# A change to a kernel

A Trainium2 kernel in raw Bass. Each change is traced through the code before it is run; then its result is given, and at the end why.

## The inputs

From the reference program:

~~~python
D_MODEL = 1024
BATCH = 1
SEQ = 512
DEPTH = 1
MEM_LEN = 256
ATT_HEADS = 16
ATT_KV_HEADS = 4
ATT_HEAD_DIM = 64
WINDOW = 128
HG_HEADS = 8
HG_DK = 128
HG_DV = D_MODEL // HG_HEADS
HG_CHUNK = 64
X_HEADS = 4
X_HEAD_DIM = D_MODEL // X_HEADS
N_GROUPS = 4
EXPERTS_PER_GROUP = 8
N_EXPERTS = N_GROUPS * EXPERTS_PER_GROUP
TOP_K = 2
EXPERT_FF = 512
EPS = 1e-6
NEG_BIG = -1e30
F_FLOOR = 1e-30
ATT_Q = ATT_HEADS * ATT_HEAD_DIM
ATT_KV = ATT_KV_HEADS * ATT_HEAD_DIM
HG_K = HG_HEADS * HG_DK
HG_V = HG_HEADS * HG_DV
IN_WIDTHS = (ATT_Q, ATT_KV, ATT_KV, HG_K, HG_K, HG_V, HG_V, D_MODEL, D_MODEL)
P_IN = ATT_Q + 2 * ATT_KV + 2 * HG_K + 2 * HG_V + 2 * D_MODEL
kernel_name = "hybrid_swa_sink_hgrn2_gated_merge_hier_moe"
_drawn_inputs = setup_inputs
def setup_inputs(seed: int = 0) -> dict:
    key = jax.random.key(seed)
    ks = jax.random.split(key, 20)
    n = jax.random.normal
    D = D_MODEL
    return {
        "x": n(ks[0], (BATCH, SEQ, D), jnp.float32),
        "mem": n(ks[1], (BATCH, MEM_LEN, D), jnp.float32),
        "mix_norm": 1.0 + 0.05 * n(ks[2], (DEPTH, D), jnp.float32),
        "w_in": n(ks[3], (DEPTH, D, P_IN), jnp.float32) * D ** -0.5,
        "b_in": 0.02 * n(ks[4], (DEPTH, P_IN), jnp.float32),
        "attn_sinks": 0.5 * n(ks[5], (DEPTH, ATT_HEADS), jnp.float32),
        "hg_lb_logits": 0.5 * n(ks[6], (DEPTH, HG_K), jnp.float32),
        "hg_out_norm": 1.0 + 0.05 * n(ks[7], (DEPTH, HG_DV), jnp.float32),
        "w_out": n(ks[8], (DEPTH, D, D), jnp.float32) * D ** -0.5,
        "cross_norm": 1.0 + 0.05 * n(ks[9], (DEPTH, D), jnp.float32),
        "mem_norm": 1.0 + 0.05 * n(ks[10], (D,), jnp.float32),
        "w_cq": n(ks[11], (DEPTH, D, D), jnp.float32) * D ** -0.5,
        "w_ckv": n(ks[12], (DEPTH, D, 2 * D), jnp.float32) * D ** -0.5,
        "w_co": n(ks[13], (DEPTH, D, D), jnp.float32) * D ** -0.5,
        "ffn_norm": 1.0 + 0.05 * n(ks[14], (DEPTH, D), jnp.float32),
        "w_router": n(ks[15], (DEPTH, D, N_GROUPS + N_EXPERTS), jnp.float32) * D ** -0.5,
        "b_router": 0.01 * n(ks[16], (DEPTH, N_GROUPS + N_EXPERTS), jnp.float32),
        "w_gate_up": n(ks[17], (DEPTH, N_EXPERTS, D, 2 * EXPERT_FF), jnp.float32) * D ** -0.5,
        "w_down": n(ks[18], (DEPTH, N_EXPERTS, EXPERT_FF, D), jnp.float32) * EXPERT_FF ** -0.5,
        "final_norm": 1.0 + 0.05 * n(ks[19], (D,), jnp.float32),
    }
def setup_inputs(seed=0):
    import zlib
    import numpy as np
    out = dict(_drawn_inputs(seed))
    spreads = {}
    factors = {'attn_sinks': 8.0,
     'cross_norm': 3.005,
     'mem_norm': 2.872,
     'ffn_norm': 2.717,
     'b_router': 6.891}
    for name, (base, spread) in spreads.items():
        noise = np.random.default_rng([zlib.crc32(name.encode()), seed]).standard_normal(out[name].shape)
        drawn = base * np.exp(spread * noise) if base else spread * noise
        out[name] = __import__('jax').numpy.asarray(drawn.astype(out[name].dtype))
    for name, factor in factors.items():
        out[name] = (out[name] * factor).astype(out[name].dtype)
    return out
~~~

## The kernel

This version passes the check below. Parts that the changes do not touch are left out, as marked.

~~~python
import numpy as np
import concourse.bass as bass
from concourse import mybir
from concourse.alu_op_type import AluOpType as ALU
from contextlib import ExitStack
F32 = mybir.dt.float32
I32 = mybir.dt.int32
U32 = mybir.dt.uint32
ACT = mybir.ActivationFunctionType
AX = mybir.AxisListType
P = 128
SEQ, D, MEM = 512, 1024, 256
NT, MT, KC = SEQ // P, MEM // P, D // P
HEADS, KVH, HD = 16, 4, 64
NJ = 8
XH, XD = 4, 256
NG, EPG, NE, FF = 4, 8, 32, 512
EPS, NEG, FLOOR, BIG = 1e-6, -1e30, 1e-30, 1e38
LN_CUT = 2.0 ** -60
ATT_SCALE, X_SCALE = HD ** -0.5, XD ** -0.5
C_QA, C_KA, C_VA, C_QH, C_FH, C_IH, C_OG, C_GA, C_GH = 0, 1024, 1280, 1536, 2560, 3584, 4608, 5632, 6656
LN_EXP_SET = "natural_log_exp_and_others"
SLOTS = 64
NB = 7
WB = 3
LEVELS = 7
class Steps:
    def __init__(self, eng, sem, turn=0, per=0):
        self.eng, self.sem, self.base, self.per, self.n = eng, sem, turn * per, per, 0
    def did(self, ins):
        self.n += 1
        ins.then_inc(self.sem, 1)
    def sync(self):
        self.eng.wait_ge(self.sem, self.base + self.n)
    def link(self, ins):
        self.did(ins)
        self.sync()
    def close(self):
        assert self.n == self.per, f"{self.n} steps in a turn, not {self.per}"
class Order:
    def __init__(self, eng):
        self.eng, self.last = eng, None
    def ended(self, sem, value):
        self.last = (sem, value)
    def wait(self):
        if self.last:
            self.eng.wait_ge(*self.last)
            self.last = None
def build_kernel(nc, x, mem, mix_norm, w_in, b_in, attn_sinks, hg_lb_logits, hg_out_norm, w_out, cross_norm,
                 mem_norm, w_cq, w_ckv, w_co, ffn_norm, w_router, b_router, w_gate_up, w_down, final_norm, out):
    with ExitStack() as whole:
        def sb(name, shape, dt=F32, ctx=whole):
            return ctx.enter_context(nc.sbuf_tensor(name, shape, dt))
        psum = [whole.enter_context(nc.psum_tensor(f"bank{i}", [P, 512], F32)) for i in range(8)]
        ident = sb("ident", [P, P])
        ones = sb("ones", [P, P])
        mean_d = sb("mean_d", [P, P])
# ... lines 58 to 77 left out
        weights_landed = {n: [whole.enter_context(nc.semaphore(f"{n}_landed{i}")) for i in range(WB)]
                          for n in ("gate_up_lo", "gate_up_hi", "down")}
        ring_landed = [whole.enter_context(nc.semaphore(f"ring_landed{q}")) for q in range(4)]
        x_kept = nc.dram_tensor("x_kept", (P, KC, SEQ), F32, kind="Internal").ap()
# ... lines 82 to 93 left out
        win_landed = [front_scope.enter_context(nc.semaphore(f"win_landed{i}")) for i in range(NB)]
# ... lines 95 to 102 left out
def memory_views(kv):
    return kv[:, 0:2].rearrange("p t d -> p (t d)").rearrange("p (k t) -> p k t", t=MEM), kv[:, 2:4]
def newton(dve, st, r, a, mean, eps):
    st.link(dve.tensor_tensor(a, r, r, ALU.mult))
    st.link(dve.scalar_tensor_tensor(a, mean, eps, a, ALU.add, ALU.mult))
    st.link(dve.tensor_scalar(a, a, -0.5, 1.5, ALU.mult, ALU.add))
    st.link(dve.tensor_tensor(r, r, a, ALU.mult))
def columns(w, n, first=0):
    return w[0].rearrange("(k p) f -> p k f", p=P)[:, :, first + n * P:first + (n + 1) * P]
def setup_phase(nc, psum, v):
    g = v
    with ExitStack() as ctx:
        def sb(name, shape, dt=F32):
            return ctx.enter_context(nc.sbuf_tensor(name, shape, dt))
        def sem(name):
            return ctx.enter_context(nc.semaphore(name))
        x_t = sb("x_first", [P, KC, SEQ])
        k_mem, mem_t, h_mix, ring = g["k_mem"], g["mem_t"], g["h_mix"], g["ring"]
        x_rows = g["x_rows"]
# ... lines 122 to 137 left out
        mm_done, evac = sem("block_mm"), sem("block_read")
        ident, ones = g["ident"], g["ones"]
        mem_cols, x_cols = slice(0, MT), slice(MT, MT + NT)
        block = ctx.enter_context(nc.Block())
        def row(a, b, t):
            return small_rows[a:b, :], t.rearrange("(k p) -> k p", p=P)
# ... lines 144 to 151 left out
        BLOCKS = KC + 4
        @block.sync
        def _(sp):
            def weights(n):
                src = columns(g["w_ckv"], n) if n < KC else columns(g["w_in"], n - KC, C_KA)
                if n >= 4:
                    sp.wait_ge(mm_done, n - 3)
                sp.dma_start(ring[:, n % 4], src).then_inc(g["ring_landed"][n % 4], 16)
# ... lines 160 to 164 left out
            sp.wait_ge(x_got, KC)
            sp.dma_start(g["x_kept"], x_t[:]).then_inc(x_spilled, 16)
            for q, c in enumerate((C_FH, C_QH, C_IH, C_QA, C_OG, C_GA, C_GH)):
                sp.dma_start(g["slot_at"][q], columns(g["w_in"], 0, c)).then_inc(g["win_landed"][q], 16)
            sp.wait_ge(x_spilled, 16)
        @block.scalar
        def _(act):
# ... lines 172 to 175 left out
            def root(rows, n, cols, before):
                for t in range(n):
                    if before + t:
                        act.wait_ge(squared, before + t)
                    c = cols.start + t
                    act.activation(squares[:], rows[:, t], ACT.Square, scale=D ** -0.5,
                                   accum_out=ss[:, c:c + 1]).then_inc(squared, 1)
                act.wait_ge(squared, before + n)
                act.activation(ln[:, cols], ss[:, cols], ACT.Ln, bias=g["eps"][:, 0:1]).then_inc(rooted, 1)
                act.wait_ge(rooted, 1 if before == 0 else 3)
                act.activation(r[:, cols], ln[:, cols], ACT.Exp, scale=-0.5).then_inc(rooted, 1)
# ... lines 187 to 192 left out
            for k in range(KC):
                act.wait_ge(tr_x, k + 1)
                act.activation(x_t[:, k], psum[4 + k % 2][:], ACT.Copy).then_inc(x_got, 1)
        @block.gpsimd
        def _(pool):
            st = Steps(pool, const)
            for t, c in ((ident, 0.0), (ones, 1.0), (g["mean_d"], 1.0 / D), (g["eps"], EPS), (g["tri"], 1.0),
                         (g["swa_mask"], 0.0), (g["level_mask"], 1.0), (g["chunk_keep"], 1.0)):
                st.did(pool.memset(t[:] if t is not g["chunk_keep"] else t, c))
            st.sync()
            st.did(pool.affine_select(out=ident[:], in_=ident[:], compare_op=ALU.not_equal, fill=1.0, base=0,
                                      pattern=[[-1, P]], channel_multiplier=1))
            st.did(pool.affine_select(out=g["tri"][:], in_=g["tri"][:], compare_op=ALU.is_gt, fill=0.0, base=0,
# ... lines 206 to 214 left out
            st.did(pool.iota(g["slot_row"][:], [[1, SLOTS]], base=0, channel_multiplier=0,
                             allow_small_or_imprecise_dtypes=True))
            st.did(pool.iota(g["pass_first"][:], [[0, NT], [SLOTS, SEQ // SLOTS - 1]], base=SLOTS,
                             channel_multiplier=0, allow_small_or_imprecise_dtypes=True))
            for l in range(LEVELS):
                h = 64 >> l
# ... lines 221 to 227 left out
        def _(pe):
            def weights_in(n):
                pe.wait_ge(g["ring_landed"][n % 4], 16 * (n // 4 + 1))
                if n >= 4:
                    pe.wait_ge(evac, n - 3)
            def memory_keys(n):
                weights_in(n)
                for k in range(KC):
                    mm = pe.matmul(psum[n % 4][:, 0:MEM], ring[:, n % 4, k], mem_t[:, k], start=(k == 0),
                                   stop=(k == KC - 1))
                mm.then_inc(mm_done, 1)
            def spread_rstd(tiles, value):
                pe.wait_ge(spread, value)
                for t in range(tiles):
                    mm = pe.matmul(psum[6][:, t * P:(t + 1) * P], ones[:], diag[:, t], start=True, stop=True)
                mm.then_inc(spread_mm, 1)
            pe.wait_ge(const, 9)
            pe.wait_ge(small_landed, 16 * n_small)
            pe.transpose(psum[7][:, 0:101], small_rows[:], ident[0:101, 0:101]).then_inc(cols_tr, 1)
            pe.wait_ge(mem_landed, 16)
            for k in range(KC):
                for t in range(MT):
                    c = k % 2 * MEM + t * P
                    mm = pe.transpose(psum[k // 2][:, c:c + P], mem_rows[:, t, k * P:(k + 1) * P], ident[:])
                mm.then_inc(tr_mem, 1)
            spread_rstd(MT, 1)
# ... lines 254 to 257 left out
            for k in range(KC):
                if k >= 2:
                    pe.wait_ge(x_got, k - 1)
                for t in range(NT):
                    mm = pe.transpose(psum[4 + k % 2][:, t * P:(t + 1) * P], x_rows[:, t, k * P:(k + 1) * P], ident[:])
                mm.then_inc(tr_x, 1)
            spread_rstd(NT, 2)
# ... lines 265 to 280 left out
        def _(dve):
# ... lines 282 to 285 left out
            def root(tiles, cols, first):
                dve.wait_ge(rooted, 2 if first == 0 else 4)
                newton(dve, st, r[:, cols], a[:, cols], ss[:, cols], g["eps"][:, 0:1])
                for t in range(tiles):
                    last = dve.tensor_scalar(diag[:, t], ident[:], r[:, first + t:first + t + 1], None, ALU.mult)
                last.then_inc(spread, 1)
            root(MT, mem_cols, 0)
# ... lines 293 to 313 left out
            def keys_out(n):
                dve.wait_ge(mm_done, n + 1)
                dve.tensor_scalar(k_mem[:, n, :], psum[n % 4][:, 0:MEM], 1.0, None, ALU.mult).then_inc(evac, 1)
# ... lines 317 to 320 left out
            for k in range(KC):
                dve.wait_ge(x_got, k + 1)
                dve.scalar_tensor_tensor(h_mix[:, k], x_t[:, k], g_mix[:, k:k + 1], rstd[:], ALU.mult,
                                         ALU.mult).then_inc(h_done, 1)
            for n in range(2, KC):
# ... lines 326 to 341 left out
def mixer_phase(nc, psum, g):
    ident, eps = g["ident"], g["eps"]
    with ExitStack() as ctx:
        def sb(name, shape, dt=F32, c=ctx):
            return c.enter_context(nc.sbuf_tensor(name, shape, dt))
        mix = g["mix"]
        with ExitStack() as inner:
            def t2(name, shape=(P, SEQ)):
                return [sb(f"{name}{i}", list(shape), c=inner) for i in range(2)]
            def sem(name):
                return inner.enter_context(nc.semaphore(name))
# ... lines 353 to 396 left out
            def score_at(u, n):
                bank = (SA, SB_) if n < 2 else (AL0, AL1)
                c = 0 if n == 0 else P if n == 1 else (n - 2) * 2 * P
                return bank[u], c, (P if n == 0 else 2 * P)
            tiles = [(u, n, half) for u in range(2) for n in range(NT) for half in range(2) if n or half]
            tile_no = {t: i for i, t in enumerate(tiles)}
            def halves(tile, h):
                v = tile[:].rearrange("p (b i) -> p b i", i=2 * h)
                return v[:, :, 0:h], v[:, :, h:2 * h]
            block = inner.enter_context(nc.Block())
            cols = (C_FH, C_QH, C_IH, C_QA, C_OG, C_GA, C_GH)
            def turns(eng, turn):
                turn(0, 0, None, 0)
                with eng.Fori(0, 3) as i:
                    turn(2 * i + 1, 1, 2 * i, i)
                    turn(2 * i + 2, 0, 2 * i + 1, i + 1)
                turn(7, 1, 6, 3)
                turn(None, 0, 7, None)
# ... lines 415 to 417 left out
                def freed(turn, q):
                    if q != 3:
                        sp.wait_ge(blocks, NB * turn + (4 if q == 2 else q + 1))
# ... lines 421 to 434 left out
            def _(pool):
                pool.memset(mean_v[:], 1.0 / P).then_inc(mv, 1)
                def turn(t, par, m, kv):
                    for q in range(NB):
                        if m is not None and q in SUBS:
                            for l in SUBS[q]:
                                sub(l, m, 1 - par)
                SUBS = {1: (-1, 0, 1, 2, 3), 3: (4,), 4: (5, 6)}
# ... lines 443 to 461 left out
            def _(pe):
# ... lines 463 to 489 left out
                def memory_values(n):
                    q = n % NB
                    pe.wait_ge(landed[q], 16 * (NJ + 1 + n // NB))
                    if n < 2:
                        pe.wait_ge(exps, 5 * NJ)
                    else:
                        pe.wait_ge(v_got, n - 1)
                    for tt in range(MT):
                        for k in range(KC):
                            mm = pe.matmul(psum[n % 2][:, tt * P:(tt + 1) * P], g["mem_t"][:, k, tt * P:(tt + 1) * P],
                                           ring[q][:, k], start=(k == 0), stop=(k == KC - 1))
                    mm.then_inc(blocks, 1)
                def level(l, m, mp):
                    pe.wait_ge(mul, 7 * m + l + 1)
                    if l in (4, 6):
                        pe.wait_ge(acc, 7 * m + l - 2)
                    h = 64 >> l
                    bank, c0 = (AL0, AL1)[l // 2 % 2], 256 * (l % 2)
                    for c in range(NT):
                        rv = rr[l % 4][:, c * P:(c + 1) * P].rearrange("p (b h) -> p b h", h=2 * h)[:, :, h:2 * h]
                        mm = pe.matmul(bank[:, c0 + c * 64:c0 + c * 64 + 64], rr[l % 4][:, c * P:(c + 1) * P], rv,
                                       start=True, stop=True)
                    mm.then_inc(lev, 1)
                def transposes(first, last):
                    for i in range(first, last):
                        u, n, half = tiles[i]
                        bank = (SA, SB_)[i // 4 % 2]
                        src = sc[:, u, n, P * half:P * half + P]
                        mm = pe.transpose(bank[:, i % 4 * P:(i % 4 + 1) * P], src, ident[:])
                    mm.then_inc(ptr, 1)
                def piece(q, m, mp):
                    if q == 0:
# ... lines 522 to 525 left out
                        for u, n in units:
# ... lines 527 to 529 left out
                            mm = pe.matmul(bank[:, c:c + w], qa[mp][rows, n * P:(n + 1) * P], kcur[mp][rows, k0:k0 + w],
                                           start=True, stop=True)
                        mm.then_inc(qk, 1)
                        for c in range(NT):
                            cs = slice(c * P, (c + 1) * P)
                            mm = pe.matmul(MX0[:, cs], kh[mp][:, cs], qh[mp][:, cs], start=True, stop=True)
                        mm.then_inc(diag, 1)
                    if q == 2:
                        pe.wait_ge(ke_r, 2 * m + 2)
                        for c in range(NT):
                            mm = pe.transpose(MX1[:, c * P:(c + 1) * P], ke[:, c * P:(c + 1) * P], ident[:])
                        mm.then_inc(ke_tr, 1)
                        pe.wait_ge(mxs, m + 1)
# ... lines 543 to 548 left out
                    if q == 4:
                        pe.wait_ge(ke_ev, m + 1)
                        pe.wait_ge(ke_r, 2 * m + 2)
                        for c in range(3):
                            mm = pe.matmul(MX0[:, c * P:(c + 1) * P], ke_t[:, c], vh[mp][:, c], start=True, stop=True)
                        mm.then_inc(st_mm, 1)
                        pe.wait_ge(pev, 4 * m + 1)
# ... lines 556 to 564 left out
                    if q == 6:
                        pe.wait_ge(pev, 4 * m + 4)
                        for n in range(NT):
                            for half in ((0, 1) if n else (1,)):
                                for u in range(2):
                                    mm = pe.matmul(MX1[u * HD:(u + 1) * HD, n * P:(n + 1) * P],
                                                   vcur[mp][:, n - 1 + half], pt[:, tile_no[u, n, half]],
                                                   start=(half == 0 or n == 0), stop=(half == 1), skip_group_check=True)
                        mm.then_inc(pvd, 1)
                        pe.wait_ge(st_up, 3 * m + 3)
                        pe.wait_ge(acc, 7 * m + 7)
                        for c in range(NT):
                            cs = slice(c * P, (c + 1) * P)
                            mm = pe.matmul(MX0[:, cs], vh[mp][:, c], aa[:, c], start=True, stop=(c == 0))
                            if c:
                                mm = pe.matmul(MX0[:, cs], state[:, c - 1], qe[:, cs], start=False, stop=True)
                        mm.then_inc(ost, 1)
                        pe.wait_ge(osqd, 3 * m + 1)
                        pe.matmul(SA[:], mean_v[:], osq[:], start=True, stop=True).then_inc(om, 1)
                turns(pe, turn)
            @block.scalar
# ... lines 586 to 614 left out
                def memory_rows(n):
                    act.wait_ge(blocks, NB * (NJ + 1) + n + 1)
                    act.wait_ge(proj_done, NJ)
                    act.activation(g["v_mem"][:, :, n * P:(n + 1) * P],
                                   psum[n % 2][:, 0:MEM].rearrange("p (t f) -> p t f", f=P), ACT.Copy).then_inc(v_got, 1)
                def decay(i, m, src):
                    act.wait_ge(dif, 8 * m + i + 1)
                    act.activation(src[:], src[:], ACT.Exp).then_inc(exd, 1)
# ... lines 623 to 659 left out
            PROJ, MIX = 11, 25
            @block.vector
            def _(dve):
# ... lines 663 to 735 left out
                def mulq(l, m, mp):
                    order.wait()
                    h = 64 >> l
                    dve.wait_ge(exd, 9 * m + l + 3)
                    if l >= 4:
                        dve.wait_ge(lev, 7 * m + l - 3)
                    dk, dq = halves(dd[l % 4], h)
                    rk, rq = halves(rr[l % 4], h)
                    kk, qq = halves(kh[mp], h)[0], halves(qh[mp], h)[1]
                    dve.tensor_tensor(rk, kk, dk, ALU.mult)
                    dve.tensor_tensor(rq, qq, dq, ALU.mult).then_inc(mul, 1)
                    order.ended(mul, 7 * m + l + 1)
# ... lines 748 to 762 left out
                def piece(q, m, mp, k):
                    order.wait()
                    if q == 0:
# ... lines 766 to 768 left out
                        dve.tensor_tensor(aa[:], MX0[:].rearrange("p (c t) -> p c t", t=P),
                                          ident[:].unsqueeze(1).broadcast_to([P, NT, P]), ALU.mult).then_inc(ke_r, 1)
                        for i, (u, n) in enumerate(units):
                            bank, c, w = score_at(u, n)
# ... lines 773 to 835 left out
def cross_phase(nc, psum, g):
    ident, eps, mix = g["ident"], g["eps"], g["mix"]
    R = g["routing"]
    NR = NG + NE
    with ExitStack() as ctx:
        def sb(name, shape, dt=F32):
            return ctx.enter_context(nc.sbuf_tensor(name, shape, dt))
        def sem(name):
            return ctx.enter_context(nc.semaphore(name))
        def over(tile, width):
            return tile[:].rearrange("p k f -> p (k f)").rearrange("p (k t) -> p k t", t=width)
        x_t = sb("x_t", [P, KC, SEQ])
        h_rows, k_mem, v_mem, ring, x_rows = g["h_rows"], g["k_mem"], g["v_mem"], g["ring"], g["x_rows"]
        W1, W2 = g["weights"][1], g["weights"][2]
        hg, q_x, o_x = over(W1[0], SEQ), over(W1[1], SEQ), over(W2[2], SEQ)
        sq = o_x
        sc = [over(W2[0], MEM)[:, NT * i:NT * (i + 1)] for i in range(2)]
        pt = [over(W2[0], SEQ)[:, 2 * MT + MT * i:2 * MT + MT * (i + 1)] for i in range(2)]
# ... lines 854 to 880 left out
        rev = sb("rev", [P, EPG])
        e_base = sb("e_base", [P, NE])
        longest_f = sb("longest_f", [P, 1])
        in_pass = sb("in_pass", [P, NT, SEQ // SLOTS - 1])
        ROUTE_EXP = (3, 25)
        LOGITS = (psum[2], psum[3], psum[6], psum[7])
        block = ctx.enter_context(nc.Block())
        @block.sync
        def _(sp):
            def weights(n):
                sp.wait_ge(mm_done, n - 3)
                src = columns((g["w_out"], g["w_cq"], g["w_co"])[n // KC], n % KC)
                sp.dma_start(ring[:, n % 4], src).then_inc(landed[n % 4], 16)
            for n in range(4, 2 * KC):
                weights(n)
            load_gate_up(sp, g, 0, 0)
            load_down(sp, g, 0, 0)
            for n in range(2 * KC, 2 * KC + 4):
                weights(n)
            load_chunk(sp, g, 1, 1, "down")
            load_chunk(sp, g, 1, 1, "gate_up_lo")
            sp.wait_ge(scores, XH)
            load_chunk(sp, g, 1, 1, "gate_up_hi")
            for n in range(2 * KC + 4, 3 * KC):
                weights(n)
            load_chunk(sp, g, 2, 2, "gate_up_lo")
            sp.wait_ge(mm_done, 3 * KC)
            load_chunk(sp, g, 2, 2, "gate_up_hi")
            load_chunk(sp, g, 2, 2, "down")
        @block.gpsimd
        def _(pool):
            pool.iota(rev[:], [[-1, EPG]], base=EPG, channel_multiplier=0,
                      allow_small_or_imprecise_dtypes=True).then_inc(consts, 1)
            pool.iota(e_base[:], [[SLOTS, NE]], base=0, channel_multiplier=0,
                      allow_small_or_imprecise_dtypes=True).then_inc(consts, 1)
            pool.wait_ge(squared, 1)
            for k in range(1, KC):
                pool.wait_ge(squared, k + 1)
                if k > 1:
                    pool.wait_ge(sq_summed, k - 1)
                pool.tensor_tensor(sq[:, 0], sq[:, 0], sq[:, k], ALU.add).then_inc(sq_summed, 1)
        @block.tensor
        def _(pe):
            def block_in(n):
                pe.wait_ge(landed[n % 4], 16 * (3 + n // 4 + 1))
                if n >= 2:
                    pe.wait_ge(evac, n - 1)
            def dense_ks(n, act, ks, ready=None):
                for k in ks:
                    if ready:
                        pe.wait_ge(ready, k + 1)
                    mm = pe.matmul(psum[n % 2][:], ring[:, n % 4, k], act[:, k], start=(k == 0), stop=(k == KC - 1))
                return mm
            def dense(n, act, ready=None):
                block_in(n)
                dense_ks(n, act, range(KC), ready).then_inc(mm_done, 1)
            def query(n):
                dense(KC + n, hg, hg_set if n == 0 else None)
            def head_scores(h):
                pe.wait_ge(evac, KC + 2 * h + 2)
                if h >= 1:
                    pe.wait_ge(exped, NT * h)
                for t in range(NT):
                    for c in range(2):
                        mm = pe.matmul(psum[2 + t // 2][:, t % 2 * MEM:(t % 2 + 1) * MEM],
                                       q_x[:, 2 * h + c, t * P:(t + 1) * P], k_mem[:, 2 * h + c],
                                       start=(c == 0), stop=(c == 1))
                mm.then_inc(scores, 1)
            def turn_probs(h):
                pe.wait_ge(normed, h + 1)
                for m in range(MT):
                    if h:
                        pe.wait_ge(rows, MT * h - MT + m + 1)
                    for t in range(NT):
                        mm = pe.transpose(psum[4 + m][:, t * P:(t + 1) * P], sc[h % 2][:, t, m * P:(m + 1) * P],
                                          ident[:])
                    mm.then_inc(turned, 1)
            def values(h):
                pe.wait_ge(rows, MT * (h + 1))
                for c in range(2):
                    if h:
                        pe.wait_ge(taken, 2 * h - 2 + c + 1)
                    else:
                        pe.wait_ge(rooted, 1)
                    for m in range(MT):
                        mm = pe.matmul(psum[6 + c][:], v_mem[:, m, (2 * h + c) * P:(2 * h + c + 1) * P],
                                       pt[h % 2][:, m], start=(m == 0), stop=(m == MT - 1))
                    mm.then_inc(outs, 1)
            def route_rows(n):
                pe.wait_ge(evac, 2 * KC + n + 1)
                if n == 0:
                    pe.wait_ge(exped, NT * XH)
                    pe.wait_ge(taken, 2 * XH)
                    pe.wait_ge(w_r_set, 1)
                    pe.wait_ge(rows, MT * XH)
                for t in range(NT):
                    mm = pe.matmul(LOGITS[t][:, 0:NR], x_t[:, n, t * P:(t + 1) * P], w_r[:, n], start=(n == 0),
                                   stop=(n == KC - 1))
                mm.then_inc(logits_mm, 1)
                if n >= 2:
                    pe.wait_ge(back_got, n - 1)
                for t in range(NT):
                    mm = pe.transpose(psum[4 + n % 2][:, t * P:(t + 1) * P], x_t[:, n, t * P:(t + 1) * P], ident[:])
                mm.then_inc(back, 1)
            for n in range(KC):
                dense(n, mix)
            query(0)
            pe.wait_ge(sq_summed, KC - 1)
            pe.matmul(psum[6][:], g["mean_d"][:], sq[:, 0], start=True, stop=True).then_inc(mean_mm, 1)
            query(1)
            query(2)
            head_scores(0)
            query(3)
            turn_probs(0)
            query(4)
            values(0)
            head_scores(1)
            query(5)
            turn_probs(1)
            query(6)
            values(1)
            head_scores(2)
            query(7)
            turn_probs(2)
            head_scores(3)
            values(2)
            early, late = range(0, KC - 2), range(KC - 2, KC)
            first, second = 2 * KC, 2 * KC + 1
            block_in(first)
            pe.wait_ge(taken, 6)
            dense_ks(first, o_x, early)
            turn_probs(3)
            block_in(second)
            dense_ks(second, o_x, early)
            values(3)
            pe.wait_ge(taken, 8)
            dense_ks(first, o_x, late).then_inc(mm_done, 1)
            dense_ks(second, o_x, late).then_inc(mm_done, 1)
            dense(2 * KC + 2, o_x)
            route_rows(0)
            for n in range(3, KC):
                dense(2 * KC + n, o_x)
                route_rows(n - 2)
            route_rows(KC - 2)
            route_rows(KC - 1)
            pe.wait_ge(chosen, 1)
            for t in range(NT):
                for u in range(t + 1):
                    mm = pe.matmul(psum[0][:, t * NE:(t + 1) * NE], (g["tri"] if u == t else g["ones"])[:], both[:, u],
                                   start=(u == 0), stop=(u == t))
            mm.then_inc(counts, 1)
            pe.wait_ge(maxrow, 1)
            pe.transpose(psum[1][0:1, 0:P], longest_f[:], ident[:]).then_inc(maxrow_got, 1)
        @block.scalar
        def _(act):
            act.preload_act_table_set(LN_EXP_SET)
            act.dma_start(x_t[:], g["x_kept"]).then_inc(x_back, 16)
            act.dma_start(w_r[:], g["w_router"][0].rearrange("(k p) f -> p k f", p=P)).then_inc(w_r_landed, 16)
            act.dma_start(gf_row[:], g["ffn_norm"][0].partition_broadcast(P)).then_inc(gf_landed, 16)
            for k in range(KC):
                act.wait_ge(evac, k + 1)
                act.activation(hg[:, k], x_t[:, k], ACT.Copy, scale=g["g_cross"][:, k:k + 1]).then_inc(hg_set, 1)
                act.activation(sq[:, k], x_t[:, k], ACT.Square).then_inc(squared, 1)
            act.wait_ge(mean_mm, 1)
            act.activation(ln[:], psum[6][:], ACT.Ln, bias=eps[:, 0:1]).then_inc(squared, 1)
            act.wait_ge(squared, KC + 1)
            act.activation(r[:], ln[:], ACT.Exp, scale=-0.5).then_inc(squared, 1)
            for h in range(XH):
                act.wait_ge(maxed, h + 1)
                if h >= 2:
                    act.wait_ge(turned, MT * (h - 1))
                for t in range(NT):
                    act.activation(sc[h % 2][:, t], psum[2 + t // 2][:, t % 2 * MEM:(t % 2 + 1) * MEM], ACT.Exp,
                                   bias=mx[:, h, t:t + 1], scale=X_SCALE,
                                   accum_out=rs[:, h, t:t + 1]).then_inc(exped, 1)
                def rows_of(h):
                    for m in range(MT):
                        act.wait_ge(turned, MT * h + m + 1)
                        if h >= 2:
                            act.wait_ge(outs, 2 * (h - 1))
                        act.activation(pt[h % 2][:, m], psum[4 + m][:], ACT.Copy).then_inc(rows, 1)
                rows_of(h)
            for n in range(KC):
                act.wait_ge(back, n + 1)
                here = x_rows[:, :, n * P:(n + 1) * P]
                act.activation(here, psum[4 + n % 2][:].rearrange("p (t f) -> p t f", f=P), ACT.Copy).then_inc(back_got, 1)
                act.wait_ge(back_got, n + 1)
                for t in range(NT):
                    if n or t:
                        act.wait_ge(sq_rows, NT * n + t)
                    act.activation(squares[:], here[:, t], ACT.Square, scale=D ** -0.5,
                                   accum_out=ss[:, t, n:n + 1]).then_inc(sq_rows, 1)
            act.wait_ge(root_s, 1)
            act.activation(ln_s[:], mean_s[:], ACT.Ln, bias=eps[:, 0:1]).then_inc(root_s, 1)
            act.wait_ge(root_s, 2)
            act.activation(r_s[:], ln_s[:], ACT.Exp, scale=-0.5).then_inc(root_s, 1)
            act.wait_ge(rt, 1)
            act.wait_ge(back_got_v, KC)
            for t in range(NT):
                act.activation(h_rows[:, t], h_rows[:, t], ACT.Copy, scale=r_s[:, t:t + 1]).then_inc(scaled, 1)
                if t == 0:
                    act.wait_ge(rt, ROUTE_EXP[0])
                    act.activation(gp[:], gp[:], ACT.Exp).then_inc(r_exp, 1)
            act.wait_ge(rt, ROUTE_EXP[1])
            act.activation(t1[:], t1[:], ACT.Exp).then_inc(r_exp, 1)
        @block.vector
        def _(dve):
            def residual(n, k):
                dve.wait_ge(mm_done, n + 1)
                dve.tensor_tensor(x_t[:, k], x_t[:, k], psum[n % 2][:], ALU.add).then_inc(evac, 1)
            def query_out(n):
                dve.wait_ge(mm_done, KC + n + 1)
                dve.tensor_tensor(q_x[:, n], psum[n % 2][:], r[:], ALU.mult).then_inc(evac, 1)
            st = Steps(dve, x_steps)
            def maxes(h):
                dve.wait_ge(scores, h + 1)
                for b in range(2):
                    st.did(dve.tensor_reduce(mx[:, h, 2 * b:2 * b + 2],
                                             psum[2 + b][:].rearrange("p (t m) -> p t m", m=MEM), AX.X, ALU.max))
                st.sync()
                dve.tensor_scalar(mx[:, h], mx[:, h], -X_SCALE, None, ALU.mult).then_inc(maxed, 1)
            def probs(h):
                dve.wait_ge(exped, NT * (h + 1))
                st.link(dve.reciprocal(den[:, h], rs[:, h]))
                dve.tensor_tensor(sc[h % 2], sc[h % 2], den[:, h].unsqueeze(2).broadcast_to([P, NT, MEM]),
                                  ALU.mult).then_inc(normed, 1)
            def head_out(h):
                for c in range(2):
                    dve.wait_ge(outs, 2 * h + c + 1)
                    dve.tensor_copy(o_x[:, 2 * h + c], psum[6 + c][:]).then_inc(taken, 1)
            dve.wait_ge(x_back, 16)
            for n in range(KC):
                residual(n, n)
            dve.wait_ge(w_r_landed, 16)
            dve.tensor_tensor(w_r[:], w_r[:], g["g_ffn"].unsqueeze(2).broadcast_to([P, KC, NR]), ALU.mult).then_inc(w_r_set, 1)
            dve.wait_ge(squared, KC + 2)
            newton(dve, st, r[:], ln[:], psum[6][:], eps[:, 0:1])
            dve.sem_inc(rooted, 1)
            query_out(0)
            query_out(1)
            query_out(2)
            maxes(0)
            probs(0)
            query_out(3)
            query_out(4)
            head_out(0)
            maxes(1)
            probs(1)
            query_out(5)
            query_out(6)
            head_out(1)
            maxes(2)
            probs(2)
            query_out(7)
            maxes(3)
            head_out(2)
            probs(3)
            head_out(3)
            dve.wait_ge(gf_landed, 16)
            def rows_scaled(n):
                dve.wait_ge(back_got, n + 1)
                c = slice(n * P, (n + 1) * P)
                dve.tensor_tensor(h_rows[:, :, c], x_rows[:, :, c],
                                  gf_row[:, c].unsqueeze(1).broadcast_to([P, NT, P]), ALU.mult).then_inc(back_got_v, 1)
            for n in range(KC):
                residual(2 * KC + n, n)
                if n >= 2:
                    rows_scaled(n - 2)
            rows_scaled(KC - 2)
            rows_scaled(KC - 1)
            dve.wait_ge(sq_rows, NT * KC)
            dve.tensor_reduce(mean_s[:], ss[:], AX.X, ALU.add).then_inc(root_s, 1)
            dve.wait_ge(root_s, 3)
            newton(dve, st, r_s[:], a_s[:], mean_s[:], eps[:, 0:1])
            k = Steps(dve, rt)
            dve.wait_ge(logits_mm, KC)
            dve.wait_ge(consts, 2)
            for t in range(NT):
                last = dve.scalar_tensor_tensor(lg[:, t], LOGITS[t][:, 0:NR], r_s[:, t:t + 1], g["router_b"][:],
                                                ALU.mult, ALU.add)
            k.link(last)
            gl = lg[:, :, 0:NG]
            def bc(t, n):
                return t[:].unsqueeze(2).broadcast_to([P, NT, n])
            k.link(dve.tensor_reduce(g1[:], gl, AX.X, ALU.max))
            k.link(dve.tensor_tensor(gp[:], gl, bc(g1, NG), ALU.subtract))
            assert k.n == ROUTE_EXP[0]
            dve.wait_ge(r_exp, 1)
            k.link(dve.tensor_reduce(g1[:], gp[:], AX.X, ALU.add))
            k.link(dve.reciprocal(g1[:], g1[:]))
            k.link(dve.tensor_tensor(gp[:], gp[:], bc(g1, NG), ALU.mult))
            k.link(dve.tensor_reduce(g1[:], gp[:], AX.X, ALU.max))
            def first_max(one, values, top, n):
                k.link(dve.tensor_tensor(one, values, bc(top, n), ALU.is_equal))
                k.link(dve.tensor_tensor(one, one, rev[:, 0:n].unsqueeze(1).broadcast_to([P, NT, n]), ALU.mult))
                k.link(dve.tensor_reduce(t1[:], one, AX.X, ALU.max))
                k.link(dve.tensor_tensor(one, one, bc(t1, n), ALU.is_equal))
# ... lines 1178 to 1221 left out
CHUNKS = {"gate_up_lo": ("w_gate_up", 0, 0), "gate_up_hi": ("w_gate_up", 4, 1), "down": ("w_down", 0, 2)}
def load_chunk(eng, g, e, w, name):
    source, k, at = CHUNKS[name]
    src = g[source][0].rearrange("e (k p) f -> e p k f", p=P)[bass.ds(e, 1), :, k:k + 4, :]
    eng.dma_start(g["weights"][w][at][:], src.rearrange("o p k f -> (o p) k f")).then_inc(g["weights_landed"][name][w], 16)
def load_gate_up(eng, g, e, w):
    load_chunk(eng, g, e, w, "gate_up_lo")
    load_chunk(eng, g, e, w, "gate_up_hi")
def load_down(eng, g, e, w):
    load_chunk(eng, g, e, w, "down")
def expert_phase(nc, psum, g):
    ident, h_rows = g["ident"], g["h_rows"]
    R = g["routing"]
    y_dram = nc.dram_tensor("expert_out", (NE * SEQ, D), F32, kind="Internal").ap()
    FC = FF // P
    with ExitStack() as ctx:
        def sb(name, shape, dt=F32, c=ctx):
            return c.enter_context(nc.sbuf_tensor(name, shape, dt))
        def sem(name, c=ctx):
            return c.enter_context(nc.semaphore(name))
# ... lines 1242 to 1250 left out
        def pick(dve, e, q, at):
            return dve.tensor_tensor(sel[q][:], g["slot_row"][:].unsqueeze(1).broadcast_to([P, NT, SLOTS]),
                                     at[:, :, bass.ds(e, 1)].broadcast_to([P, NT, SLOTS]), ALU.is_equal)
        def gather(pe, q, bank):
            for t in range(NT):
                for half in range(2):
                    mm = pe.matmul(bank[half * SLOTS:(half + 1) * SLOTS, :], sel[q][:, t],
                                   h_rows[:, t, half * 512:(half + 1) * 512], start=(t == 0), stop=(t == NT - 1))
            return mm
        def turn_rows(pe, bank):
            for c in range(KC // 2):
                mm = pe.transpose(bank[:, c * P:(c + 1) * P], xr[:, c * P:(c + 1) * P], ident[:])
            return mm
        def gate_up(pe, q, w, bank, ks):
            for k in ks:
                k_half, c = divmod(k, KC // 2)
                halves = weights[w][k_half][:, c].rearrange("p (u h f) -> p h u f", u=2, h=2)
                for half in range(2):
                    out_rows = bank[half * SLOTS:(half + 1) * SLOTS, :].rearrange("p (u f) -> p u f", u=2)
                    mm = pe.matmul(out_rows, xg[q][:, c, k_half], halves[:, half], start=(k == 0), stop=(k == KC - 1))
            return mm
        def turn_hidden(pe, q, bank):
            for c in range(2):
                mm = pe.transpose(bank[:, c * P:(c + 1) * P], hh[q][:, c * P:(c + 1) * P], ident[:])
            return mm
        def take_hidden(act, q, bank):
            return act.activation(h_t[q][:].rearrange("p c h s -> p (c h s)"), bank[:, 0:2 * P], ACT.Copy)
        def down(pe, q, w, bank):
            for f in range(FC):
                half, c = divmod(f, 2)
                for n in range(2):
                    mm = pe.matmul(bank[n * SLOTS:(n + 1) * SLOTS, :], h_t[q][:, c, half], weights[w][2][:, f, n * 512:(n + 1) * 512],
                                   start=(f == 0), stop=(f == FC - 1))
            return mm
        def store_halves(act, row, yy_q, stored):
            for n in range(2):
                act.dma_start(y_dram[row, n * 512:(n + 1) * 512],
                              yy_q[n * SLOTS:(n + 1) * SLOTS, :]).then_inc(stored, 16)
        with ExitStack() as inner:
            def s2(name):
                return [sem(f"{name}{i}") for i in range(2)]
# ... lines 1292 to 1298 left out
            G, R_, U, Y, T = psum[0], psum[1], (psum[2], psum[3]), (psum[4], psum[5]), (psum[6], psum[7])
            PAIRS = NE // 2
            def after(eng, s, n):
                if not isinstance(n, int) or n > 0:
                    eng.wait_ge(s, n)
            FIRST, EACH, LOOPS = 8, 6, 3
            def over_experts(eng, turn):
                for e in range(FIRST):
                    turn(e, e % 2, e % WB, e // 2, e // WB)
                with eng.Fori(0, LOOPS) as i:
                    for n in range(EACH):
                        e = FIRST + n
                        turn(EACH * i + e, e % 2, e % WB, EACH // 2 * i + e // 2, EACH // WB * i + e // WB)
                for e in range(FIRST + EACH * LOOPS, NE):
                    turn(e, e % 2, e % WB, e // 2, e // WB)
            @block.sync
            def _(sp):
                def turn(e, q, w, i, j):
                    if not (isinstance(e, int) and e >= NE - WB):
                        sp.wait_ge(gu_mm, e + 1)
                        load_gate_up(sp, g, e + WB, w)
                    if not (isinstance(e, int) and (e < 1 or e - 1 >= NE - WB)):
                        sp.wait_ge(dn_mm, e)
                        load_down(sp, g, e - 1 + WB, (w - 1) % WB)
                over_experts(sp, turn)
            @block.tensor
            def _(pe):
                def gather_of(e, q):
                    pe.wait_ge(picked, e + 1)
                    after(pe, xr_got, e)
                    gather(pe, q, R_).then_inc(gathered, 1)
                def rows_of(e):
                    pe.wait_ge(xr_got, e + 1)
                    turn_rows(pe, G).then_inc(turned, 1)
# ... lines 1333 to 1335 left out
                def hidden_of(e, q):
                    pe.wait_ge(hid, e + 1)
                    after(pe, hid_got, e - 1)
                    turn_hidden(pe, q, T[q]).then_inc(hid_turned, 1)
                def down_of(e, q, w, j):
                    pe.wait_ge(hid_got, e + 1)
                    pe.wait_ge(dn[w], 16 * j + 16)
                    after(pe, y_got, e - 1)
                    down(pe, q, w, Y[q]).then_inc(dn_mm, 1)
# ... lines 1345 to 1366 left out
                def take(e, q):
                    act.wait_ge(turned, e + 1)
                    after(act, gu_mm, e - 1)
                    act.activation(xg[q][:].rearrange("p c h s -> p (c h s)"), G[:], ACT.Copy).then_inc(gath_got, 1)
                def gathered_rows(e):
                    act.wait_ge(gathered, e + 1)
                    after(act, turned, e)
                    act.activation(xr[:], R_[:], ACT.Copy).then_inc(xr_got, 1)
                def rows_out(e, q, i):
                    act.wait_ge(dn_mm, e + 1)
                    after(act, stored[q], 32 * i)
                    act.activation(yy[q][:], Y[q][:], ACT.Copy).then_inc(y_got, 1)
                    row = bass.ds(act.snap(e * SLOTS) if not isinstance(e, int) else e * SLOTS, SLOTS)
                    act.wait_ge(y_got, e + 1)
                    store_halves(act, row, yy[q], stored[q])
                def hidden_rows(e, q):
                    act.wait_ge(hid_turned, e + 1)
                    after(act, dn_mm, e - 1)
                    take_hidden(act, q, T[q]).then_inc(hid_got, 1)
                def turn(e, q, w, i, j):
                    if not (isinstance(e, int) and e == 0):
                        hidden_rows(e - 1, 1 - q)
                    act.wait_ge(gu_mm, e + 1)
                    after(act, hid, e - 1)
                    act.activation(ee[q][:], U[q][:, 0:FF // 2], ACT.Exp, scale=-1.0).then_inc(ex, 1)
                    if not (isinstance(e, int) and e == NE - 1):
                        take(e + 1, 1 - q)
                    if not (isinstance(e, int) and e >= NE - 2):
                        gathered_rows(e + 2)
                    if not (isinstance(e, int) and e == 0):
                        rows_out(e - 1, 1 - q, i + q - 1)
# ... lines 1398 to 1407 left out
                def choose(e, q):
                    after(dve, gathered, e - 1)
                    pick(dve, e, q, R["at_slot"]).then_inc(picked, 1)
# ... lines 1411 to 1428 left out
def overflow_pass(nc, psum, g, v):
    R = g["routing"]
# ... lines 1431 to 1436 left out
    FC = FF // P
    PASSES = SEQ // SLOTS - 1
    with ExitStack() as ctx:
# ... lines 1440 to 1442 left out
        used = ctx.enter_context(nc.semaphore("over_steps"))
        HALF = NE // 2
        LOADS = len(range(0, NE, WB))
        block = ctx.enter_context(nc.Block())
        G, R_, U, Y, T = psum[0], psum[1], psum[2], psum[4], psum[6]
        def turns(eng, turn):
            n = eng.value_load(R["longest"][0:1, 0:1], min_val=0, max_val=SEQ - 1)
            with eng.If(n >= SLOTS):
                with eng.Fori(0, PASSES) as p:
                    with eng.Fori(0, NE) as e:
                        turn(p, e, p * NE + e)
        @block.sync
        def _(sp):
            def turn(p, e, n):
                sp.wait_ge(stored, 32 * (n + HALF))
                load_gate_up(sp, g, e, 0)
                load_down(sp, g, e, 0)
            turns(sp, turn)
# ... lines 1461 to 1514 left out
def finish_phase(nc, psum, g, y_dram):
    x_rows, eps, R = g["x_rows"], g["eps"], g["routing"]
    with ExitStack() as ctx:
        def sb(name, shape, dt=F32):
            return ctx.enter_context(nc.sbuf_tensor(name, shape, dt))
        def sem(name):
            return ctx.enter_context(nc.semaphore(name))
# ... lines 1522 to 1530 left out
        def _(pool):
            def rows_of(table):
                for t in range(NT):
                    for y, row in ((y1, R["row_1"]), (y2, R["row_2"])):
                        pool.indirect_dma_start(out=y[:, t, :], out_offset=None, in_=table,
                                                in_offset=bass.IndirectOffsetOnAxis(ap=row[:, t:t + 1], axis=0)
                                                ).then_inc(got[t], 16)
            longest = pool.value_load(R["longest"][0:1, 0:1], min_val=0, max_val=SEQ - 1)
            with pool.If(longest >= SLOTS):
                rows_of(y_dram[:, :])
            with pool.Else():
                rows_of(y_dram[0:NE * SLOTS, :])
        @block.sync
        def _(sp):
            sp.dma_start(final_g[:], g["final_norm"].partition_broadcast(P)).then_inc(g_landed, 16)
            for t in range(NT):
                sp.wait_ge(done, t + 1)
                sp.dma_start(g["out"][0].rearrange("(n p) d -> n p d", p=P)[t], y2[:, t]).then_inc(stored, 16)
            sp.wait_ge(stored, 16 * NT)
# ... lines 1550 to 1553 left out
            def total(t):
                dve.wait_ge(got[t], 32)
                k.did(dve.tensor_scalar(y1[:, t], y1[:, t], R["weight_1"][:, t:t + 1], None, ALU.mult))
                k.sync()
                k.link(dve.scalar_tensor_tensor(y1[:, t], y2[:, t], R["weight_2"][:, t:t + 1], y1[:, t], ALU.mult,
                                                ALU.add))
                dve.tensor_tensor(x_rows[:, t], x_rows[:, t], y1[:, t], ALU.add).then_inc(summed, 1)
            def scaled(t):
                dve.wait_ge(sq_done, 3 * t + 3)
                c = slice(t, t + 1)
                newton(dve, k, rf[:, c], af[:, c], ss[:, c], eps[:, 0:1])
                dve.scalar_tensor_tensor(y2[:, t], x_rows[:, t], rf[:, c], final_g[:], ALU.mult,
                                         ALU.mult).then_inc(done, 1)
# ... lines 1567 to 1572 left out
        def _(act):
            act.preload_act_table_set(LN_EXP_SET)
            for t in range(NT):
                c = slice(t, t + 1)
                act.wait_ge(summed, t + 1)
                if t:
                    act.wait_ge(sq_done, 3 * t)
                act.activation(sqf[:], x_rows[:, t], ACT.Square, scale=D ** -0.5, accum_out=ss[:, c]).then_inc(sq_done, 1)
                act.wait_ge(sq_done, 3 * t + 1)
                act.activation(lnf[:, c], ss[:, c], ACT.Ln, bias=eps[:, 0:1]).then_inc(sq_done, 1)
                act.wait_ge(sq_done, 3 * t + 2)
                act.activation(rf[:, c], lnf[:, c], ACT.Exp, scale=-0.5).then_inc(sq_done, 1)
_INS = ["x", "mem", "mix_norm", "w_in", "b_in", "attn_sinks", "hg_lb_logits", "hg_out_norm", "w_out", "cross_norm",
        "mem_norm", "w_cq", "w_ckv", "w_co", "ffn_norm", "w_router", "b_router", "w_gate_up", "w_down", "final_norm"]
def kernel(**inputs):
# ... lines 1588 to 1591 left out
    for name in _INS:
        a = np.ascontiguousarray(inputs[name])
        arrays[f"in_{name}"] = a
        args.append(nc.dram_tensor(f"in_{name}", a.shape, mybir.dt.from_np(a.dtype), kind="ExternalInput").ap())
    out = nc.dram_tensor("out", (1, SEQ, D), F32, kind="ExternalOutput").ap()
# ... lines 1597 to 1600 left out
~~~

## The check

Each version is built for the chip and then run in the instruction-level simulator with its race detector on. The run must end, and the outputs must be finite and agree with the reference within bounds. A version can fail by a data race, a semaphore race, a deadlock, NaN or inf, wrong values, a read of memory that it has not written, or a refusal by the build. The simulator fills memory that was never written with NaN and refuses most reads of bytes that still belong to an earlier tile.

## Change 1, to the kernel above

~~~diff
--- before.py
+++ after.py
@@ -1023,12 +1023,17 @@
                 route_rows(n - 2)
             route_rows(KC - 2)
             route_rows(KC - 1)
+            def keep_warm(n):
+                for _ in range(n):
+                    pe.matmul(psum[1][:], ident[:], x_t[:, 0], start=True, stop=True)
+            keep_warm(11)
             pe.wait_ge(chosen, 1)
             for t in range(NT):
                 for u in range(t + 1):
                     mm = pe.matmul(psum[0][:, t * NE:(t + 1) * NE], (g["tri"] if u == t else g["ones"])[:], both[:, u],
                                    start=(u == 0), stop=(u == t))
             mm.then_inc(counts, 1)
+            keep_warm(4)
             pe.wait_ge(maxrow, 1)
             pe.transpose(psum[1][0:1, 0:P], longest_f[:], ident[:]).then_inc(maxrow_got, 1)
         @block.scalar
~~~

### Trace

1. Hunk, all on the TensorE queue of `cross_phase`.
 - A new local `keep_warm(n)` issues n matmuls, each writing all of `psum[1][:]` ([128, 512] fp32), with `ident[:]` as stationary operand and `x_t[:, 0]` as moving operand, `start=True, stop=True`, and no semaphore.
 - `keep_warm(11)` stands after `route_rows(KC - 1)` and before `pe.wait_ge(chosen, 1)`.
 - `keep_warm(4)` stands after the `counts` increment and before `pe.wait_ge(maxrow, 1)`.
 - No wait, increment, tensor or DMA is removed or moved.

2. Legality of the operands. `ident` is [128, 128] fp32 in SBUF and `x_t[:, 0]` is [128, 512] fp32 in SBUF, both from partition 0. The output is 512 fp32 = 2048 bytes per partition, exactly one bank, which the Trainium skill's PSUM page gives as the limit for one matmul. `dense_ks` has the same shapes: a [128, 128] block of `ring`, a 512-wide row, and `psum[n % 2][:]`. Contraction is 128 on both sides. SBUF growth is zero, since nothing is allocated.

3. Question: can the first warm matmul overwrite bank 1 before its last useful contents are read? The writers of bank 1 before it in `cross_phase` are `dense_ks(n, ...)` with odd n; the last is n = 2*8 + 7 = 23, in `dense(2 * KC + n, o_x)` at n = 7.
 - Its reader is `residual(23, 7)`, which does `x_t[:, k], psum[n % 2][:]` and increments `evac`.
 - The `evac` count: residuals 0 to 7 give 8, `query_out` 0 to 7 give 16, residuals 16 to 23 give 24.
 - `route_rows(7)` begins with `pe.wait_ge(evac, 2 * KC + n + 1)` = 24. The value 24 needs that last residual finished, as the increment hangs on the instruction itself.
 - `keep_warm(11)` is issued after this wait on the same queue, so the bank is drained. That wait closes it.

4. Question: is `x_t[:, 0]` stable while the fifteen matmuls read it? It is loaded through `x_back`, then rewritten by `residual(0, 0)` and by `residual(16, 0)`, which raises `evac` to 17. `route_rows(0)` waits for 17 and `route_rows(7)` for 24, so all writes to slice 0 precede the first warm read. The other printed uses (`hg`, `sq`, the `LOGITS` matmuls, the earlier transposes) read `x_t`. The prefetch DMAs go to `weights[w]`, whose tensors hold `hg`, `q_x`, `o_x`, `sc` and `pt`; `x_t` is its own `sb("x_t", ...)`. Its bytes are freed only when `ctx` ends, after the block.

5. Question: does another engine touch bank 1 during either burst, a collision by bank and quadrant?
 - ScalarE after this point reads `psum[4 + n % 2]` for `back`, then only SBUF (`mean_s`, `h_rows`, `gp`, `t1`).
 - VectorE reads `LOGITS`, banks 2, 3, 6, 7, and bank 6 earlier through `newton`. It also has the consumer of `counts` in bank 0.
 - GpSimd does only `iota` and SBUF adds.
 - Lines 1178 to 1221 are left out. Bank 1 holds only the residual product and warm data until the last transpose, whose completion `maxrow_got` signals, so a use of the row maximum has to follow that signal.
 Printed lines show no concurrent access.

6. Burst 1 against the counts matmuls: bank 1 against bank 0, so the accumulation groups of `psum[0]` with `start=(u == 0)` keep their bits; `first_mm` clears only its own bank. `residual(22, 6)`, the last printed reader of bank 0 before the counts, is also covered by `evac` 24.

7. Burst 2 against `pe.transpose(psum[1][0:1, 0:P], longest_f[:], ident[:])`. All are TensorE instructions on full-height tiles. The Trainium skill's TensorE page has matmuls starting and completing in program order, with only weight loads pulled ahead. The transpose therefore lands last and overwrites partition 0, columns 0 to 127, while `maxrow_got` rides on it. The warm groups are each closed by `stop=True`, so none is left open. Trips of the loop: first, middle and eleventh all overwrite with the same product; nothing accumulates.

8. Semaphores. `mm.then_inc(counts, 1)` still attaches to the last counts matmul, because `keep_warm` binds no `mm` outside itself. `logits_mm`, `back`, `mm_done` and `evac` keep their totals. The warm matmuls wait on nothing, so no cycle through `chosen` or `maxrow` can form; they only delay the queue.

9. Values. `ident` was completed in `setup_phase` and has served every transpose since; `x_t[:, 0]` is the finite residual row. The products are finite and are not read by any printed line before the transpose replaces the corner of interest. The next phase writes bank 1 first by `gather` with `start=(t == 0)`, so stale contents do not add.

10. Weighing. No fault was met. The riskiest new access is the first warm write to `psum[1]` after the residual read, closed by `route_rows(7)` waiting for `evac` 24. The forecast is that the check is passed, with a small remainder for the unprinted VectorE lines.

Verdict before the run: it passes the check (chance of passing: 95 in 100).

### Result

The version passed the check. It also gave the right result on a Trainium2 chip.

## Why change 1 passed

A near version failed with a data race:

~~~text
RaceCondition: Single-core race (core 0)
READ(weights_2down) without proper synchronization with prior op WRITE(weights_2down) that updates down_landed2 to 16, but this READ only waited on down_landed2 >= 0. The prior op is SDMA packets on HWDGE queue of SP (qSPDynamicHW) engines 0,1,2,3,4,5,6,7,8,9,10,11,12,13,14,15 (#111 on engine 0).
Prior Instruction I-3273 :  SP DMACopy out=[dt.float32@weights_2down_set:[[4096, 128], [1024, 4], [1, 1024]]] in=[dt.float32@in_w_down_set+1048576:[[1024, 128], [131072, 4], [1, 1024]]] queue=qSPDynamicHW mode=Copy oob_is_err=True cce_op=AluOpType.bypass single_packet=False ant_dge_precooked=True  update:S[down_landed2]+=16
[cut]
~~~

From that version to this one:

~~~diff
--- before.py
+++ after.py
@@ -1026,5 +1026,5 @@
             def keep_warm(n):
                 for _ in range(n):
-                    pe.matmul(psum[1][:], ident[:], o_x[:, 0], start=True, stop=True)
+                    pe.matmul(psum[1][:], ident[:], x_t[:, 0], start=True, stop=True)
             keep_warm(11)
             pe.wait_ge(chosen, 1)
~~~

The easiest place to break is the choice of moving operand. `keep_warm` is issued after the last dense product, and that product's increment is what lets SP reuse memory: `sp.wait_ge(mm_done, 3 * KC)` (24) is followed by `load_chunk(sp, g, 2, 2, "down")`, which writes `g["weights"][2][2]`. `o_x` is a view of those bytes, `over(W2[2], SEQ)`.

The near version read `o_x[:, 0]` in `keep_warm`, with no wait on the landing semaphore. Its message reports that: the prior op is SP's DMA into `weights_2down`, and the READ only waited on `down_landed2 >= 0`. The reader's own instruction is cut; it is likely a warm matmul, since only that operand differs.

The version here reads `x_t[:, 0]`. `x_t = sb("x_t", [P, KC, SEQ])` is a separate tensor that no printed prefetch writes. Its last write to slice 0, `residual(16, 0)`, brings `evac` to 17, and `route_rows(7)` has waited for 24. The same wait drains bank 1 of `residual(23, 7)`.

The deciding rule comes from the message and the code: a read of a buffer after the signal that releases it to a DMA that refills it needs a wait that covers that DMA's landing.

The trace in hindsight. Step 4 decided it: it sets the prefetch DMAs against `weights[w]`, "whose tensors hold `hg`, `q_x`, `o_x`, `sc` and `pt`", and places `x_t` outside them. Step 3's wait for `evac` 24 closes the write to bank 1. Recounted: `evac` 8, 16 and 24, 17 after `residual(16, 0)`, and 11 + 4 = 15 warm matmuls. Step 5 rested in part on left-out VectorE lines, with the guess that the row maximum is used only after `maxrow_got`; the simulator pass settles that no race was reported there, and the chip run gave the right result.

To carry over. When filler matmuls are added after a block's last product, check whether the operand is a view of a buffer that a prefetch DMA refills once that product's semaphore is met, not only whether the PSUM bank is free.
